# A change to a kernel

A Trainium2 kernel in Tile for eight cores. Each change is traced through the code before it is run; then its result is given, and at the end why.

## The inputs

From the reference program:

~~~python
D_MODEL = 1024
BATCH = 1
SEQ = 512
DEPTH = 1
CHUNK = 64
N_META = 16
HEAD_DIM = 64
N_Q_HEADS = 8
N_KV_HEADS = 2
Q_PER_KV = N_Q_HEADS // N_KV_HEADS
ATTN_WIDTH = N_Q_HEADS * HEAD_DIM
KV_WIDTH = N_KV_HEADS * HEAD_DIM
WINDOW = 128
WINDOW_CHUNKS = WINDOW // CHUNK
LRU_WIDTH = D_MODEL // 2
LRU_BLOCKS = 8
LRU_BLOCK = LRU_WIDTH // LRU_BLOCKS
CONV_WIDTH = 4
LRU_C = 8.0
MIX_WIDTH = ATTN_WIDTH + LRU_WIDTH
IN_WIDTH = ATTN_WIDTH + 2 * KV_WIDTH + 2 * LRU_WIDTH
D_FF = 2816
EPS = 1e-6
ATTN_SCALE = HEAD_DIM ** -0.5
NEG_INF = -1e30
kernel_name = "hymba_rglru_swa_sink_macaron"
_drawn_inputs = setup_float32
def setup_float32(seed: int = 0) -> dict:
    key = jax.random.key(0)
    ks = jax.random.split(key, 26)
    f32 = jnp.float32
    def nrm(k, shape, scale):
        return jax.random.normal(k, shape, f32) * scale
    def gain(k, shape):
        return 1.0 + 0.05 * jax.random.normal(k, shape, f32)
    a0 = jax.random.uniform(ks[14], (DEPTH, LRU_WIDTH), f32, minval=0.9, maxval=0.999)
    sig = a0 ** (1.0 / LRU_C)
    lru_lambda = jnp.log(sig) - jnp.log1p(-sig)
    return {
        "x": nrm(ks[0], (BATCH, SEQ, D_MODEL), 1.0),
        "meta_tokens": nrm(ks[1], (N_META, D_MODEL), 1.0),
        "ffn1_norm": gain(ks[2], (DEPTH, D_MODEL)),
        "ffn1_w_gate": nrm(ks[3], (DEPTH, D_MODEL, D_FF), D_MODEL ** -0.5),
        "ffn1_w_up": nrm(ks[4], (DEPTH, D_MODEL, D_FF), D_MODEL ** -0.5),
        "ffn1_w_down": nrm(ks[5], (DEPTH, D_FF, D_MODEL), D_FF ** -0.5),
        "mix_norm": gain(ks[6], (DEPTH, D_MODEL)),
        "w_in": nrm(ks[7], (DEPTH, D_MODEL, IN_WIDTH), D_MODEL ** -0.5),
        "attn_sinks": nrm(ks[8], (DEPTH, N_Q_HEADS), 1.0),
        "conv_w": nrm(ks[9], (DEPTH, CONV_WIDTH, LRU_WIDTH), CONV_WIDTH ** -0.5),
        "conv_b": nrm(ks[10], (DEPTH, LRU_WIDTH), 0.02),
        "lru_wa": nrm(ks[11], (DEPTH, LRU_BLOCKS, LRU_BLOCK, LRU_BLOCK), LRU_BLOCK ** -0.5),
        "lru_ba": nrm(ks[12], (DEPTH, LRU_BLOCKS, LRU_BLOCK), 0.02),
        "lru_wx": nrm(ks[13], (DEPTH, LRU_BLOCKS, LRU_BLOCK, LRU_BLOCK), LRU_BLOCK ** -0.5),
        "lru_bx": nrm(ks[15], (DEPTH, LRU_BLOCKS, LRU_BLOCK), 0.02),
        "lru_lambda": lru_lambda,
        "attn_out_norm": gain(ks[16], (DEPTH, ATTN_WIDTH)),
        "lru_out_norm": gain(ks[17], (DEPTH, LRU_WIDTH)),
        "w_out": nrm(ks[18], (DEPTH, MIX_WIDTH, D_MODEL), MIX_WIDTH ** -0.5),
        "ffn2_norm": gain(ks[19], (DEPTH, D_MODEL)),
        "ffn2_w_gate": nrm(ks[20], (DEPTH, D_MODEL, D_FF), D_MODEL ** -0.5),
        "ffn2_w_up": nrm(ks[21], (DEPTH, D_MODEL, D_FF), D_MODEL ** -0.5),
        "ffn2_w_down": nrm(ks[22], (DEPTH, D_FF, D_MODEL), D_FF ** -0.5),
        "final_norm": gain(ks[23], (D_MODEL,)),
    }
def setup_float32(seed=0):
    import zlib
    import numpy as np
    out = dict(_drawn_inputs(seed))
    spreads = {}
    factors = {'attn_sinks': 8.0, 'lru_ba': 8.0, 'lru_bx': 8.0, 'ffn2_norm': 3.917}
    for name, (base, spread) in spreads.items():
        noise = np.random.default_rng([zlib.crc32(name.encode()), seed]).standard_normal(out[name].shape)
        drawn = base * np.exp(spread * noise) if base else spread * noise
        out[name] = __import__('jax').numpy.asarray(drawn.astype(out[name].dtype))
    for name, factor in factors.items():
        out[name] = (out[name] * factor).astype(out[name].dtype)
    return out
def setup_inputs():
    return {k: jnp.asarray(v).astype(jnp.bfloat16) for k, v in setup_float32(0).items()}
~~~

## The kernel

This version passes the check below. Parts that the changes do not touch are left out, as marked.

~~~python
import math
from concourse import mybir
import concourse.bass as bass
from concourse.masks import make_identity
BF = mybir.dt.bfloat16
F = mybir.dt.float32
A = mybir.AluOpType
AF = mybir.ActivationFunctionType
AX = mybir.AxisListType
G8 = [list(range(8))]
EPS = 1e-6
FS = (128, 128, 96)
HW = (272, 256)
LN_EXP = "natural_log_exp_and_others"
def input_shard_spec():
    C = ("core_a", "core_b", "hbm")
    return {
        "ffn1_w_gate": (None, None, C),
        "ffn1_w_up": (None, None, C),
        "ffn1_w_down": (None, C, None),
        "ffn2_w_gate": (None, None, C),
        "ffn2_w_up": (None, None, C),
        "ffn2_w_down": (None, C, None),
    }
def kernel(tc, ins, outs):
    nc = tc.nc
    out = outs[0]
    V, S, P, T, Q = nc.vector, nc.scalar, nc.gpsimd, nc.tensor, nc.sync
    x, meta = ins["x"], ins["meta_tokens"]
    with tc.sbuf_pool(name="sb", bufs=1) as sb, \
# ... lines 31 to 33 left out
        with tc.manual_schedule():
            def bank(name, dt=F, n=512):
                return pp.tile([128, n], dt, name=name, tag="b")
            def dep(a, b, why="order"):
                tc.add_manual_dep(a.ins, b.ins.name, mybir.DependencyInfo(mybir.DependencyClass.Sync, mybir.DependencyReason.DATA), reason=why)
            bigs = []
            def big(out_, in_, after=None):
                i = Q.dma_start(out=out_, in_=in_)
                if len(bigs) >= 3:
                    dep(i, bigs[-3])
                if after is not None:
                    dep(i, after)
                bigs.append(i)
                return i
            S.preload_act_table_set(LN_EXP)
            zer = sb.tile([128, 180], BF, name="zer")
            V.memset(zer[:], 0.0)
            ones = sb.tile([128, 128], BF, name="ones")
            V.memset(ones[:], 1.0)
            hA_ = ph.tile([128, 512], F, name="hA", tag="hA")
            hB_ = ph.tile([128, 512], F, name="hB", tag="hB")
            hT = [t[:, 0:332].rearrange("p (c r) -> p c r", c=4) for t in (hA_, hB_)]
            def hcol(c):
                return hT[c // 4][:, c % 4, :]
            def warm2(n):
                t = bank("wm")
                for _ in range(n):
                    T.matmul(t[:, 0:180], ones[:], zer[:], start=True, stop=True)
            def warm(n, fresh=False, after=None):
                for k in range(n):
                    m = T.matmul(hA_[:, 332:512], ones[:], zer[:], start=fresh, stop=fresh, skip_group_check=True)
                    if after is not None and k == 0:
                        dep(m, after)
            xn = [sb.tile([128, 2, 1024], BF, name=f"xn{i}", tag=f"u{i}") for i in range(2)]
            xb = {3: xn[0][:, 0, :], 2: xn[0][:, 1, :], 1: xn[1][:, 0, :], 0: xn[1][:, 1, :]}
            xv = x[0, :, :].rearrange("(s b t) d -> b s t d", s=8, b=4)
            mn = sb.tile([16, 1024], BF, name="mn")
            par = sb.tile([52, 128], BF, name="par")
            wg1 = sb.tile([128, 8, 352], BF, name="wg1", tag="wg")
            wu1 = sb.tile([128, 8, 352], BF, name="wu1", tag="wu")
            wd1 = sb.tile([128, 3, 1024], BF, name="wd1", tag="wd1")
            Q.dma_start(out=xb[3], in_=xv[3])
            Q.dma_start(out=xb[2], in_=xv[2])
            S.dma_start(out=mn[:], in_=meta[:, :])
            S.dma_start(out=par[0:8, :], in_=ins["ffn1_norm"][0, :].rearrange("(r p) -> r p", p=128))
            for w_, nm_ in ((wg1, "ffn1_w_gate"), (wu1, "ffn1_w_up")):
                for i in range(2):
                    Q.dma_start(out=w_[:, 4 * i:4 * i + 4, :],
                                in_=ins[nm_][0, 512 * i:512 * i + 512, :].rearrange("(k p) f -> p k f", p=128))
            Q.dma_start(out=xb[1], in_=xv[1])
            Q.dma_start(out=xb[0], in_=xv[0])
            Q.dma_start(out=wd1[:, 0:2, :], in_=ins["ffn1_w_down"][0, 0:256, :].rearrange("(k p) f -> p k f", p=128))
            Q.dma_start(out=wd1[0:96, 2, :], in_=ins["ffn1_w_down"][0, 256:352, :])
            ident = sb.tile([128, 128], BF, name="ident")
            make_identity(nc, ident[:])
            epst = sb.tile([128, 1], F, name="epst")
            V.memset(epst[:], EPS)
            ssx = sb.tile([128, 5], F, name="ssx")
            V.memset(ssx[:], 0.0)
            tiny = sb.tile([128, 1], F, name="tiny")
            V.memset(tiny[:], -1.2e-7)
            den = sb.tile([128, 4], F, name="den")
            ssf = sb.tile([128, 2], F, name="ssf")
            sel16 = sb.tile([128, 16], BF, name="sel16")
            self_ = sb.tile([128, 16], F, name="self_")
            V.tensor_reduce(out=self_[:], in_=ident[:].rearrange("p (r m) -> p m r", r=8), axis=AX.X, op=A.add)
            V.tensor_scalar(out=sel16[:], in0=self_[:], scalar1=0.5, scalar2=None, op0=A.mult)
            selB = sb.tile([128, 2, 32], BF, name="selB")
            V.memset(selB[:], 0.0)
            for b in range(2):
                V.tensor_copy(out=selB[:, b, 16 * b:16 * b + 16], in_=sel16[:])
            gsel = sb.tile([128, 4, 32], F, name="gsel")
            gself = sb.tile([128, 32], F, name="gself")
            V.tensor_reduce(out=gself[:], in_=ident[:].rearrange("p (q m) -> p m q", q=4), axis=AX.X, op=A.add)
            V.tensor_copy(out=gsel[:], in_=gself[:].unsqueeze(1).to_broadcast([128, 4, 32]))
            id2 = sb.tile([128, 64], BF, name="id2")
            V.tensor_tensor(out=id2[:], in0=ident[:, 0:64], in1=ident[:, 64:128], op=A.add)
            sel3 = sb.tile([24, 3], BF, name="sel3")
            sel3f = sb.tile([24, 3], F, name="sel3f")
            V.tensor_reduce(out=sel3f[:], in_=ident[0:24, 0:24].rearrange("p (r m) -> p m r", r=8), axis=AX.X, op=A.add)
            V.tensor_scalar(out=sel3[:], in0=sel3f[:], scalar1=0.5, scalar2=None, op0=A.mult)
            ind = sb.tile([4, 332], BF, name="ind")
            V.tensor_copy(out=ind[:].rearrange("p (b r) -> p b r", b=4), in_=ident[0:4, 0:4].unsqueeze(2).to_broadcast([4, 4, 83]))
            V.memset(den[:], 0.0)
            V.memset(ssf[:], 0.0)
            xl = sb.tile([120, 1024], BF, name="xl")
            P.memset(xl[64:96, :], 0.0)
            qb = sb.tile([128, 4, 128], BF, name="qb")
            P.memset(qb[:], 0.0)
            xt = sb.tile([128, 4, 86], BF, name="xt")
            P.memset(xt[:, :, 0:3], 0.0)
            b0 = sb.tile([128, 4, 64], F, name="b0")
            P.memset(b0[:], 0.0)
            d0 = sb.tile([128, 4, 9], F, name="d0")
# ... lines 128 to 135 left out
            rx = sb.tile([128, 5], F, name="rx")
            xnT = sb.tile([128, 8, 528], BF, name="xnT")
            g1 = sb.tile([128, 8], F, name="g1")
            def sumsq(col, src, n, eng):
                junk = wk.tile([128, 1024], BF, name="junk", bufs=2)
                if eng is S:
                    S.activation(out=junk[0:n], in_=src, func=AF.Square, accum_out=ssx[0:n, col:col + 1])
                else:
                    V.scalar_tensor_tensor(out=junk[0:n], in0=src, scalar=1.0, in1=src, op0=A.mult, op1=A.mult,
                                           accum_out=ssx[0:n, col:col + 1])
            def rstd(c0, c1):
                S.activation(out=rx[:, c0:c1], in_=ssx[:, c0:c1], func=AF.Ln, bias=epst[:], scale=1.0 / 1024)
                S.activation(out=rx[:, c0:c1], in_=rx[:, c0:c1], func=AF.Exp, scale=-0.5)
            def diag(col, n):
                dg = wk.tile([128, 128], BF, name="dg", bufs=5)
                V.tensor_scalar(out=dg[0:n, 0:n], in0=ident[0:n, 0:n], scalar1=rx[0:n, col:col + 1], scalar2=None, op0=A.mult)
                return dg
            def xmm(b, dg):
                ts = []
                for h in range(2):
                    t = bank("xt")
                    for c in range(4):
                        T.matmul(t[:, 128 * c:128 * c + 128], xb[b][:, 512 * h + 128 * c:512 * h + 128 * c + 128], dg[:],
                                 start=(c == 0), stop=(c == 3))
                    ts.append(t)
                return ts
            def xev(b, ts, h):
                c0 = 16 + 128 * (3 - b)
                t = ts[h]
                if h == 0:
                    V.tensor_tensor(out=xnT[:, 0:4, c0:c0 + 128], in0=t[:].rearrange("p (c r) -> p c r", c=4),
                                    in1=g1[:, 0:4].unsqueeze(2).to_broadcast([128, 4, 128]), op=A.mult)
                else:
                    for c in range(4):
                        S.activation(out=xnT[:, 4 + c, c0:c0 + 128], in_=t[:, 128 * c:128 * c + 128], func=AF.Copy,
                                     scale=g1[:, 4 + c:5 + c])
            warm(28, True)
            pg = bank("pg", BF, 64)
            T.transpose(pg[:, 0:8], par[0:8, :], ident[0:8, 0:8])
            sumsq(0, xb[3], 128, S)
            rstd(0, 1)
            d3 = wk.tile([128, 128], BF, name="dg", bufs=5)
            S.activation(out=d3[:], in_=ident[:], func=AF.Copy, scale=rx[:, 0:1])
            sumsq(1, mn[:], 16, V)
            V.tensor_copy(out=g1[:], in_=pg[:, 0:8])
            sumsq(2, xb[2], 128, V)
            rstd(1, 3)
            t3 = xmm(3, d3)
            warm(12, True)
            xev(3, t3, 0)
            dm, d2 = diag(1, 16), diag(2, 128)
# ... lines 187 to 191 left out
            V.tensor_tensor(out=xnT[:, :, 0:16], in0=tm[:, 0:128].rearrange("p (c r) -> p c r", c=8),
                            in1=g1[:].unsqueeze(2).to_broadcast([128, 8, 16]), op=A.mult)
            xev(2, t2, 0)
            xev(2, t2, 1)
            sumsq(3, xb[1], 128, S)
            sumsq(4, xb[0], 128, V)
            rstd(3, 5)
            d1_, d0_ = diag(3, 128), diag(4, 128)
            pid = V.partition_id()
            mtab = sb.tile([128, 8], BF, name="mtab")
            V.memset(mtab[:], 0.0)
            V.memset(mtab[:, 0:1], -1e30 / 128)
            mrow = sb.tile([128, 128], BF, name="mrow")
            V.memset(mrow[:], 1.0)
            msel = sb.tile([128, 1], F, name="msel")
            V.tensor_copy(out=msel[:], in_=mtab[:, bass.ds(pid, 1)])
            V.tensor_scalar(out=mrow[:], in0=mrow[:], scalar1=msel[:], scalar2=None, op0=A.mult)
            rsel = sb.tile([120, 83], BF, name="rsel")
            V.memset(rsel[:], 0.0)
# ... lines 211 to 213 left out
            wqs = [sb.tile([128, 4, 512], BF, name=f"wqs{i}", tag=f"u{i}") for i in range(2)]
            wr = sb.tile([128, 8, 1280], BF, name="wr")
# ... lines 216 to 225 left out
            cb = sb.tile([4, 128], BF, name="cb")
            ba = sb.tile([4, 128], BF, name="ba")
            bx = sb.tile([4, 128], BF, name="bx")
# ... lines 229 to 231 left out
            wab = sb.tile([128, 4, 128], BF, name="wab")
            wxb = sb.tile([128, 4, 128], BF, name="wxb")
# ... lines 234 to 239 left out
            snk_b = sb.tile([128, 4], BF, name="snk_b")
            for h in range(2):
                P.dma_start(out=snk_b[64 * h:64 * h + 64, :], in_=ins["attn_sinks"][0, 4 * h:4 * h + 4].partition_broadcast(64))
            gfin = sb.tile([128, 256], BF, name="gfin")
            for q in range(4):
                P.dma_start(out=gfin[32 * q:32 * q + 32, :], in_=ins["final_norm"][256 * q:256 * q + 256].partition_broadcast(32))
            act1 = sb.tile([128, 3, 528], BF, name="act1")
            actm = sb.tile([128, 3, 40], BF, name="actm")
            pm = sb.tile([40, 1024], BF, name="pm")
            pb = [sb.tile([128, 1024], BF, name=f"pb{b}", tag=f"pb{b}") for b in range(4)]
            rm = sb.tile([128, 1024], BF, name="rm")
            rh = sb.tile([24, 1024], BF, name="rh")
            rb = [sb.tile([128, 1024], BF, name=f"rb{b}", tag=f"rb{b}") for b in range(4)]
            def mm_half(w_, ts, mv, width):
                for k in range(8):
                    for f in range(3):
                        n = FS[f]
                        T.matmul(ts[f][0:n, 0:width], w_[:, k, 128 * f:128 * f + n], mv(k), start=(k == 0), stop=(k == 7),
                                 skip_group_check=True)
            def glu(f, gs, us, dst, width):
                n = FS[f]
                sg = wk.tile([128, 272], F, name="sg")
                S.activation(out=sg[0:n, 0:width], in_=gs[f][0:n, 0:width], func=AF.Silu)
                V.tensor_tensor(out=dst, in0=us[f][0:n, 0:width], in1=sg[0:n, 0:width], op=A.mult)
            def down(act_ap, wd, m, dst, split=False):
                for c0, c1, e in ((0, 512, V), (512, 768, S), (768, 1024, V)) if split else ((0, 512, V), (512, 1024, S)):
                    t = bank("dn")
                    for f in range(3):
                        n = FS[f]
                        T.matmul(t[0:m, 0:c1 - c0], act_ap(f)[0:n], wd[0:n, f, c0:c1], start=(f == 0), stop=(f == 2))
                    if e is V:
                        ev = V.tensor_copy(out=dst[0:m, c0:c1], in_=t[0:m, 0:c1 - c0])
                    else:
                        S.copy(out=dst[0:m, c0:c1], in_=t[0:m, 0:c1 - c0])
                return ev
            def mmf(w_, t, f, mv, width):
                n = FS[f]
                for k in range(8):
                    T.matmul(t[0:n, 0:width], w_[:, k, 128 * f:128 * f + n], mv(k), start=(k == 0), stop=(k == 7))
# ... lines 279 to 282 left out
            dgc = sb.tile([128, 16, 128], BF, name="dgc")
            us = []
            def glu0(f):
                n = FS[f]
                glu(f, gs, us, act1[0:n, f, 0:272], 272)
                V.tensor_copy(out=actm[0:n, f, 0:16], in_=act1[0:n, f, 0:16])
                V.tensor_copy(out=actm[0:n, f, 16:40].rearrange("p (s j) -> p s j", s=8),
                              in_=act1[0:n, f, 0:128].rearrange("p (s t) -> p s t", s=8)[:, :, 13:16])
# ... lines 291 to 304 left out
            par_sb = sb.tile([128, 52], F, name="par_sb")
# ... lines 306 to 315 left out
            nsnk = sb.tile([128, 4], F, name="nsnk")
            V.tensor_scalar(out=nsnk[:], in0=snk_b[:], scalar1=-1.0, scalar2=None, op0=A.mult)
            wq = [sb.tile([128, 4, 512], BF, name=f"wq{i}", tag=f"w{i}") for i in range(2)]
            def fold_win(k):
                V.tensor_scalar(out=wr[:, k, :], in0=wr[:, k, :], scalar1=gmix[:, k:k + 1], scalar2=None, op0=A.mult)
            def fold_wq(k):
                V.tensor_scalar(out=wq[k // 4][:, k % 4, :].rearrange("p (j h d) -> p j h d", j=4, h=2),
                                in0=wqs[k // 4][:, k % 4, :].rearrange("p (h j d) -> p j h d", h=2, j=4),
                                scalar1=gmix[:, k:k + 1], scalar2=0.125, op0=A.mult, op1=A.mult)
            wo = sb.tile([128, 8, 1024], BF, name="wo")
            def fold_wo(k):
                g_ = ga[:, k:k + 1] if k < 4 else gl[:, k - 4:k - 3]
                V.tensor_scalar(out=wo[:, k, :], in0=wo[:, k, :], scalar1=g_, scalar2=None, op0=A.mult)
            for k in range(4):
                fold_win(k)
            with tc.collective(replica_groups=G8, shared_outs=[rm[:], rh[:]] + [r[:] for r in rb], sems=6) as cc:
                def send1(b):
                    i2 = cc.remote_dma_broadcast_einops(rb[b][:], pb[b][:], remote_sem=cc.sems[2 + b], rearrange="R (S p) f -> S (R p) f")
                    cc.wait_inc(cc.sems[2 + b], i2, acquire=[rb[b][:]])
                def blk(b):
                    return lambda f: act1[:, f, 16 + 128 * (3 - b):144 + 128 * (3 - b)]
                def hsum(b):
                    for c in range(8):
                        T.matmul(hcol(c)[:, 16 * b:16 * b + 16], rb[b][:, 128 * c:128 * c + 128], sel16[:],
                                 start=False, stop=(b == 0 and c % 4 == 3), skip_group_check=True)
# ... lines 341 to 366 left out
                wg2 = sb.tile([128, 8, 352], BF, name="wg2", tag="wg")
                wu2 = sb.tile([128, 8, 352], BF, name="wu2", tag="wu")
                wd2 = sb.tile([128, 3, 1024], BF, name="wd2", tag="wd2")
# ... lines 370 to 400 left out
                sp = sb.tile([128, 4], F, name="sp")
                spm = sb.tile([128, 4], F, name="spm")
# ... lines 403 to 408 left out
            hb = sb.tile([128, 8, 83], BF, name="hb")
            sq = sb.tile([128, 8, 83], BF, name="sq")
# ... lines 411 to 416 left out
            def xproj(b):
                for c in range(8):
                    T.matmul(xpv[:, b, :], wr[:, c, 256 + 128 * b:384 + 128 * b], hb[:, c, :],
                             start=(b == 0 and c == 0), stop=(b == 3 and c == 7), skip_group_check=True)
# ... lines 421 to 431 left out
            r1 = sb.tile([128, 83], F, name="r1")
            S.activation(out=r1[:], in_=ssb[:, 0:83], func=AF.Ln, bias=epst[:], scale=1.0 / 1024)
            S.activation(out=r1[:], in_=r1[:], func=AF.Exp, scale=-0.5)
            kt = sb.tile([128, 83], BF, name="kt")
            vt = sb.tile([83, 128], BF, name="vt")
            r1n = sb.tile([83, 1], F, name="r1n")
            r1q = sb.tile([128, 1], F, name="r1q")
            rj = sb.tile([128, 83], F, name="rj")
            kAll = sb.tile([128, 8, 64], BF, name="kAll")
            vAll = sb.tile([64, 8, 128], BF, name="vAll")
            cAll = sb.tile([128, 8, 8], F, name="cAll")
            cs_ = sb.tile([128, 8], F, name="cs_")
            with tc.collective(replica_groups=G8, shared_outs=[kAll[:], vAll[:], cAll[:]], sems=3) as cc:
# ... lines 445 to 455 left out
                kpr = sb.tile([128, 64], BF, name="kpr")
                vpr = sb.tile([80, 128], BF, name="vpr")
# ... lines 458 to 470 left out
                xc = sb.tile([128, 4, 83], BF, name="xc")
# ... lines 472 to 481 left out
                nm = sb.tile([128, 4], F, name="nm")
                pr = sb.tile([128, 4, 144], BF, name="pr")
                es = sb.tile([128, 4], F, name="es")
# ... lines 485 to 491 left out
                for i in range(2):
                    t = bank("sp")
                    tv = t[:, 0:288].rearrange("p (j r) -> p j r", j=2)
                    for jj in range(2):
                        j = 2 * i + jj
                        T.matmul(tv[:, jj, 64:144], qb[:, j, :], kt[:, 0:80], start=(jj == 0), stop=False, skip_group_check=True)
                    T.matmul(tv[:, :, 0:64], ones[:], mrow[:], start=False, stop=False, skip_group_check=True)
                    for jj in range(2):
                        j = 2 * i + jj
                        T.matmul(tv[:, jj, 0:64], qb[:, j, :], kpr[:], start=False, stop=(jj == 1), skip_group_check=True)
                    sps.append(tv)
                for c in range(8):
                    T.matmul(kv[0:83, 128:256], hb[:, c, :], wr[:, c, 128:256], start=False, stop=(c == 7), skip_group_check=True)
                vt_i = lambda: V.tensor_scalar(out=vt[:], in0=kv[0:83, 128:256], scalar1=r1n[:], scalar2=None, op0=A.mult)
                gp = bank("gp")
                gpv = gp[:, 0:256].rearrange("p (b r) -> p b r", b=4)
                for b in range(4):
                    for c in range(8):
                        T.matmul(gpv[:, b, :], wr[:, c, 768 + 128 * b:896 + 128 * b], hb[:, c, 0:64],
                                 start=(b == 0 and c == 0), stop=(b == 3 and c == 7), skip_group_check=True)
                for i in range(2):
                    V.tensor_reduce(out=nm[:, 2 * i:2 * i + 2], in_=sps[i], axis=AX.X, op=A.max, negate=True)
                tr = sb.tile([128, 4, 83], F, name="tr")
                ti = sb.tile([128, 4, 83], F, name="ti")
                la = sb.tile([128, 4, 83], F, name="la")
                aa = sb.tile([128, 4, 83], F, name="aa")
                e2 = sb.tile([128, 4, 83], F, name="e2")
                uu = sb.tile([128, 4, 83], F, name="uu")
                def pexp(j):
                    S.activation(out=pr[:, j, :], in_=sps[j // 2][:, j % 2, :], func=AF.Exp, bias=nm[:, j:j + 1], scale=r1q[:],
                                 accum_out=den[:, j:j + 1])
                S.activation(out=tr[:], in_=rps[0], func=AF.Exp, scale=-1.0)
                S.activation(out=tr[:], in_=tr[:], func=AF.Ln, bias=1.0)
                S.activation(out=ti[:], in_=rps[1], func=AF.Exp, scale=-1.0)
                S.activation(out=tr[:], in_=tr[:], func=AF.Exp, scale=-1.0)
                la_i = V.tensor_tensor(out=la[:], in0=tr[:], in1=sp[:].unsqueeze(2).to_broadcast([128, 4, 83]), op=A.mult)
                V.scalar_tensor_tensor(out=nm[:], in0=nm[:], scalar=r1q[:], in1=nsnk[:], op0=A.mult, op1=A.min)
                V.tensor_tensor(out=es[:], in0=nm[:], in1=nsnk[:], op=A.subtract)
                vt_i()
                i1 = cc.remote_dma_broadcast_einops(vAll[:], vt[0:64, :], remote_sem=cc.sems[1], repeat="R p f -> S p R f")
                cc.wait_inc(cc.sems[1], i1, acquire=[vAll[:]])
                warm(18, after=la_i)
                S.activation(out=ti[:], in_=ti[:], func=AF.Ln, bias=1.0)
                S.activation(out=aa[:], in_=la[:], func=AF.Exp)
                S.activation(out=e2[:], in_=la[:], func=AF.Exp, scale=2.0, bias=tiny[:])
                S.activation(out=ti[:], in_=ti[:], func=AF.Exp, scale=-1.0)
                S.activation(out=e2[:], in_=e2[:], func=AF.Ln, scale=-1.0, bias=1.0)
                su_i = S.activation(out=e2[:], in_=e2[:], func=AF.Exp, scale=0.5)
                gt = sb.tile([128, 4, 64], F, name="gt")
                gw = sb.tile([128, 4, 64], F, name="gw")
                V.tensor_tensor(out=gt[:], in0=gpv, in1=r1[:, 0:64].unsqueeze(1).to_broadcast([128, 4, 64]), op=A.mult)
                P.tensor_tensor(out=gw[:], in0=gt[:], in1=gt[:], op=A.mult)
                P.tensor_scalar(out=gw[:], in0=gw[:], scalar1=0.044715, scalar2=1.0, op0=A.mult, op1=A.add)
                P.tensor_tensor(out=gw[:], in0=gw[:], in1=gt[:], op=A.mult)
                ac = sb.tile([128, 4, 64], F, name="ac")
                ao = sb.tile([128, 4, 64], F, name="ao")
                V.tensor_copy(out=b0[:, :, 0:1], in_=aa[:, :, 19:20])
                V.memset(aa[:, :, 0:1], 0.0)
                V.memset(aa[:, :, 19:20], 0.0)
                V.tensor_copy(out=ao[:], in_=aa[:, :, 19:83])
                V.tensor_tensor(out=uu[:], in0=ti[:], in1=xc[:], op=A.mult)
                V.tensor_tensor_scan(out=ac[:].rearrange("p b t -> p (b t)"), data0=ao[:].rearrange("p b t -> p (b t)"),
                                     data1=b0[:].rearrange("p b t -> p (b t)"), initial=0.0, op0=A.mult, op1=A.add)
                V.tensor_tensor(out=uu[:], in0=uu[:], in1=e2[:], op=A.mult)
                d1 = sb.tile([128, 4, 9], F, name="d1")
                hh = sb.tile([128, 4, 83], F, name="hh")
                V.tensor_tensor_scan(out=hh[:].rearrange("p b t -> p (b t)"), data0=aa[:].rearrange("p b t -> p (b t)"),
                                     data1=uu[:].rearrange("p b t -> p (b t)"), initial=0.0, op0=A.mult, op1=A.add)
                V.tensor_copy(out=cs_[:, 0:4].unsqueeze(2), in_=ac[:, :, 63:64])
                cs_i = V.tensor_copy(out=cs_[:, 4:8].unsqueeze(2), in_=hh[:, :, 82:83])
                i0 = cc.remote_dma_broadcast_einops(cAll[:], cs_[:], remote_sem=cc.sems[2], repeat="R p f -> S p R f")
                cc.wait_inc(cc.sems[2], i0, acquire=[cAll[:]])
                big(w2[1][0][:, 4:8, :], w2[1][1][:, 4:8, :], after=cs_i)
                big(wd2[:, 0:2, :], ins["ffn2_w_down"][0, 0:256, :].rearrange("(k p) f -> p k f", p=128), after=cs_i)
                big(wd2[0:96, 2, :], ins["ffn2_w_down"][0, 256:352, :], after=cs_i)
                V.tensor_copy(out=d1[:, :, 0:1], in_=hh[:, :, 15:16])
                V.tensor_copy(out=vpr[0:64, :], in_=vAll[:, bass.ds(pidv, 1), :].rearrange("p o f -> p (o f)"))
                S.activation(out=es[:], in_=es[:], func=AF.Exp)
                warm(34, after=su_i)
                for j in range(4):
                    pexp(j)
                S.activation(out=gw[:], in_=gw[:], func=AF.Exp, scale=-2.0 * math.sqrt(2.0 / math.pi))
                S.activation(out=gw[:], in_=gw[:], func=AF.Ln, bias=1.0)
                S.activation(out=gw[:], in_=gw[:], func=AF.Exp, scale=-1.0)
            V.tensor_tensor(out=den[:], in0=den[:], in1=es[:], op=A.add)
            V.reciprocal(out=den[:], in_=den[:])
            for j in range(4):
                V.tensor_scalar(out=pr[:, j, :], in0=pr[:, j, :], scalar1=den[:, j:j + 1], scalar2=None, op0=A.mult)
            t1 = [bank("t1a", BF, 512), bank("t1b", BF, 512)]
            pt = [sb.tile([80, 512], BF, name=f"pt{a}") for a in range(2)]
            for k in range(8):
                P.tensor_scalar(out=wu2[:, k, :], in0=wu2[:, k, :], scalar1=g2[:, k:k + 1], scalar2=None, op0=A.mult)
            for j in range(4):
                for a in range(2):
                    T.transpose(t1[a][0:80, 128 * j:128 * j + 128], pr[:, j, 64 - 64 * a:144 - 64 * a], ident[:])
            S.copy(out=pt[0][:], in_=t1[0][0:80, :])
            V.tensor_copy(out=d0[:, :, 1:9], in_=cAll[:, :, 0:4].rearrange("p r b -> p b r"))
            V.tensor_copy(out=d1[:, :, 1:9], in_=cAll[:, :, 4:8].rearrange("p r b -> p b r"))
            cc_ = sb.tile([128, 4, 9], F, name="cc_")
            V.tensor_tensor_scan(out=cc_[:].rearrange("p b t -> p (b t)"), data0=d0[:].rearrange("p b t -> p (b t)"),
                                 data1=d1[:].rearrange("p b t -> p (b t)"), initial=0.0, op0=A.mult, op1=A.add)
            car = sb.tile([128, 4], F, name="car")
            V.tensor_copy(out=car[:].unsqueeze(2), in_=cc_[:, :, bass.ds(pid, 1)])
            V.tensor_copy(out=pt[1][:], in_=t1[1][0:80, :])
            yl = sb.tile([128, 4, 64], F, name="yl")
            V.tensor_tensor(out=yl[:], in0=ac[:], in1=car[:].unsqueeze(2).to_broadcast([128, 4, 64]), op=A.mult)
            V.tensor_tensor(out=gt[:], in0=gw[:], in1=gt[:], op=A.mult)
            V.tensor_tensor(out=yl[:], in0=yl[:], in1=hh[:, :, 19:83], op=A.add)
            V.tensor_tensor(out=yl[:], in0=yl[:], in1=gt[:], op=A.mult)
            warm2(6)
            yp = bank("yp")
            T.matmul(yp[:], vt[0:80, :], pt[0][:], start=True, stop=False)
            T.matmul(yp[:], vpr[:], pt[1][:], start=False, stop=True)
            ypv = yp[:].rearrange("p (j h q) -> p j h q", j=4, h=2)
            sqa = sb.tile([128, 4, 64], BF, name="sqa")
            for h in range(2):
                ps = slice(64 * h, 64 * h + 64)
                S.activation(out=sqa[ps], in_=ypv[ps, :, h, :], func=AF.Square)
            warm2(6)
            ssa = bank("ssa")
            for j in range(4):
                T.matmul(ssa[:, 0:64], ones[:], sqa[:, j, :], start=(j == 0), stop=(j == 3))
            sql = sb.tile([128, 4, 64], BF, name="sql")
            ra = sb.tile([128, 64], F, name="ra")
            S.activation(out=ra[:], in_=ssa[:, 0:64], func=AF.Ln, bias=epst[:], scale=1.0 / 512)
            S.activation(out=ra[:], in_=ra[:], func=AF.Exp, scale=-0.5)
            S.activation(out=sql[:], in_=yl[:], func=AF.Square)
            ya = sb.tile([128, 4, 64], BF, name="ya")
            for h in range(2):
                ps = slice(64 * h, 64 * h + 64)
                V.tensor_tensor(out=ya[ps], in0=ypv[ps, :, h, :], in1=ra[ps].unsqueeze(1).to_broadcast([64, 4, 64]), op=A.mult)
            def wout(k0, y, last):
                for c in range(8):
                    for k in range(4):
                        T.matmul(hcol(c)[:, 0:64], wo[:, k0 + k, 128 * c:128 * c + 128], y[:, k, :],
                                 start=False, stop=(last and k == 3 and c % 4 == 3), skip_group_check=True)
            for k in range(6, 8):
                fold_wo(k)
            for k in range(8):
                V.tensor_scalar(out=wg2[:, k, :], in0=wg2[:, k, :], scalar1=g2[:, k:k + 1], scalar2=None, op0=A.mult)
            ssl = bank("ssl")
            for j in range(4):
                T.matmul(ssl[:, 0:64], ones[:], sql[:, j, :], start=(j == 0), stop=(j == 3))
            warm2(4)
            wout(0, ya, False)
            rl = sb.tile([128, 64], F, name="rl")
            S.activation(out=rl[:], in_=ssl[:, 0:64], func=AF.Ln, bias=epst[:], scale=1.0 / 512)
            S.activation(out=rl[:], in_=rl[:], func=AF.Exp, scale=-0.5)
            yb = sb.tile([128, 4, 64], BF, name="yb")
            V.tensor_tensor(out=yb[:], in0=yl[:], in1=rl[:].unsqueeze(1).to_broadcast([128, 4, 64]), op=A.mult)
            warm2(4)
            wout(4, yb, True)
            T0 = (32, 0)
            h2a = [sb.tile([128, 8, 8, 32], BF, name=f"h2a{i}", tag=f"u{i}") for i in range(2)]
            oA = [sb.tile([128, 8, 256], BF, name=f"oA{i}", tag=f"w{i}") for i in range(2)]
            hi = [sb.tile([128, 8, 32], BF, name=f"hi{i}") for i in range(2)]
            lo = [sb.tile([128, 8, 32], BF, name=f"lo{i}") for i in range(2)]
            sq2 = sb.tile([128, 8, 64], BF, name="sq2")
            r2 = sb.tile([128, 64], F, name="r2")
            r2A = sb.tile([128, 8, 64], F, name="r2A")
            for i in range(2):
                cs = slice(4 * i, 4 * i + 4)
                S.copy(out=hi[0][:, cs, :], in_=hT[i][:, :, 32:64])
                V.tensor_copy(out=hi[1][:, cs, :], in_=hT[i][:, :, 0:32])
                S.activation(out=sq2[:, cs, :], in_=hT[i][:, :, 0:64], func=AF.Square)
            ss2 = bank("ss2")
            for c in range(8):
                T.matmul(ss2[:, 0:64], ones[:], sq2[:, c, :], start=(c == 0), stop=(c == 7))
            S.activation(out=r2[:], in_=ss2[:, 0:64], func=AF.Ln, bias=epst[:], scale=1.0 / 1024)
            S.activation(out=r2[:], in_=r2[:], func=AF.Exp, scale=-0.5)
            rc = [sb.tile([128, 1024], BF, name=f"rc{b}", tag=f"rb{b}") for b in range(4)]
            pc = [sb.tile([128, 1024], BF, name=f"pc{b}", tag=f"pb{b}") for b in range(4)]
            act2 = sb.tile([128, 3, 512], BF, name="act2")
            rf = sb.tile([128, 2], F, name="rf")
            ot = [sb.tile([128, 256], BF, name=f"ot{g}") for g in range(2)]
            S.preload_act_table(AF.Silu)
            with tc.collective(replica_groups=G8, shared_outs=[h[:] for h in h2a] + [r2A[:]] + [r[:] for r in rc] + [o[:] for o in oA], sems=9) as cc:
                def sendh(i):
                    i0 = cc.remote_dma_broadcast_einops(h2a[i][:], hi[i][:], remote_sem=cc.sems[i], repeat="R p c f -> S p R c f")
                    cc.wait_inc(cc.sems[i], i0, acquire=[h2a[i][:]])
                sendh(0)
# ... lines 673 to 675 left out
                for g in range(2):
                    for i in range(2):
                        cs = slice(4 * i, 4 * i + 4)
                        V.tensor_tensor(out=lo[g][:, cs, :], in0=hT[i][:, :, T0[g]:T0[g] + 32], in1=hi[g][:, cs, :], op=A.subtract)
                warm2(16)
                fp_ = ph.tile([128, 512], F, name="fp", tag="hA")
                fp = fp_[:].rearrange("p (g f) -> p g f", g=2)
                for g in range(2):
                    for c in range(8):
                        q = c // 2
                        t = fp[32 * q:32 * q + 32, g, 128 * (c % 2):128 * (c % 2) + 128]
                        T.matmul(t, hi[g][:, c, :], ident[:], start=(g == 0 and c % 2 == 0), stop=False, skip_group_check=True)
                        T.matmul(t, lo[g][:, c, :], ident[:], start=False, stop=False, skip_group_check=True)
                def mv2(i):
                    return lambda k: h2a[i][:, :, k, :].rearrange("p s (b t) -> p b s t", b=2)
                def send2(b):
                    i2 = cc.remote_dma_broadcast_einops(rc[b][:], pc[b][:], remote_sem=cc.sems[2 + b], rearrange="R (S p) f -> S (R p) f")
                    cc.wait_inc(cc.sems[2 + b], i2, acquire=[rc[b][:]])
                def blk2(b):
                    return lambda f: act2[:, f, 128 * ((b + 2) % 4):128 * ((b + 2) % 4) + 128]
                def fsum(b, g):
                    for q in range(4):
                        T.matmul(fp[32 * q:32 * q + 32, g, :], selB[:, b % 2, :], rc[b][:, 256 * q:256 * q + 256],
                                 start=False, stop=(g == 1 and b == 0), skip_group_check=True)
                def final(g):
                    junk = wk.tile([128, 256], BF, name="fjunk")
                    S.activation(out=junk[:], in_=fp[:, g, :], func=AF.Square, accum_out=ssf[:, g:g + 1])
                    t = bank("fs")
                    T.matmul(t[:, 0:1], gsel[:].rearrange("p a m -> p (a m)"), ssf[:, g:g + 1], start=True, stop=True)
                    S.activation(out=rf[:, g:g + 1], in_=t[:, 0:1], func=AF.Ln, bias=epst[:], scale=1.0 / 1024)
                    S.activation(out=rf[:, g:g + 1], in_=rf[:, g:g + 1], func=AF.Exp, scale=-0.5)
                    V.scalar_tensor_tensor(out=ot[g][:], in0=fp[:, g, :], scalar=rf[:, g:g + 1], in1=gfin[:], op0=A.mult, op1=A.mult)
                    i3 = cc.remote_dma_broadcast_einops(oA[g][:], ot[g][:], remote_sem=cc.sems[6 + g], repeat="R p f -> S p R f")
                    cc.wait_inc(cc.sems[6 + g], i3, acquire=[oA[g][:]])
                def gate2(f, i, gs):
                    n = FS[f]
                    rv = r2A[0:n, :, T0[i]:T0[i] + 32].rearrange("p s (b t) -> p b s t", b=2)
                    v4 = lambda t: t.rearrange("p (b s t) -> p b s t", b=2, s=8)
                    sg = wk.tile([128, 256], F, name="sg2", bufs=6)
                    V.tensor_tensor(out=v4(sg[0:n, :]), in0=v4(gs[f][0:n, 0:256]), in1=rv, op=A.mult)
                    S.activation(out=sg[0:n, :], in_=sg[0:n, :], func=AF.Silu)
                    P.tensor_tensor(out=v4(sg[0:n, :]), in0=v4(sg[0:n, :]), in1=rv, op=A.mult)
                    return sg
                def up2(f, i, us, sg):
                    n = FS[f]
                    V.tensor_tensor(out=act2[0:n, f, 256 * i:256 * i + 256], in0=us[f][0:n, 0:256], in1=sg[0:n, :], op=A.mult)
                gs, us, sgs = [], [], []
                for f in range(3):
                    gs.append(bank("g2p"))
                    mmf(wg2, gs[f], f, mv2(0), 256)
                    sgs.append(gate2(f, 0, gs))
                for f in range(3):
# ... lines 728 to 758 left out
~~~

## The check

Each version is built for the chip and then run in the instruction-level simulator with its race detector on. The run must end, and the outputs must be finite and agree with the reference within bounds. A version can fail by a data race, a semaphore race, a deadlock, NaN or inf, wrong values, a read of memory that it has not written, or a refusal by the build. The simulator fills memory that was never written with NaN and refuses most reads of bytes that still belong to an earlier tile. Tile gives a tile its slot at its first write; tiles of one tag take their slots in the order in which the code first writes them, while other ready work may be reordered; a deadlock over slots is found when the kernel is built.

## Change 1, to the kernel above

~~~diff
--- before.py
+++ after.py
@@ -91,7 +91,7 @@
             ssx = sb.tile([128, 5], F, name="ssx")
             V.memset(ssx[:], 0.0)
             tiny = sb.tile([128, 1], F, name="tiny")
-            V.memset(tiny[:], -1.2e-7)
+            V.memset(tiny[:], 1.0 + 1.2e-7)
             den = sb.tile([128, 4], F, name="den")
             ssf = sb.tile([128, 2], F, name="ssf")
             sel16 = sb.tile([128, 16], BF, name="sel16")
@@ -169,16 +169,17 @@
                     for c in range(4):
                         S.activation(out=xnT[:, 4 + c, c0:c0 + 128], in_=t[:, 128 * c:128 * c + 128], func=AF.Copy,
                                      scale=g1[:, 4 + c:5 + c])
-            warm(28, True)
+            warm(20, True)
             pg = bank("pg", BF, 64)
             T.transpose(pg[:, 0:8], par[0:8, :], ident[0:8, 0:8])
+            warm(8, True)
             sumsq(0, xb[3], 128, S)
             rstd(0, 1)
             d3 = wk.tile([128, 128], BF, name="dg", bufs=5)
             S.activation(out=d3[:], in_=ident[:], func=AF.Copy, scale=rx[:, 0:1])
             sumsq(1, mn[:], 16, V)
+            sumsq(2, xb[2], 128, V)
             V.tensor_copy(out=g1[:], in_=pg[:, 0:8])
-            sumsq(2, xb[2], 128, V)
             rstd(1, 3)
             t3 = xmm(3, d3)
             warm(12, True)
@@ -262,7 +263,7 @@
                 S.activation(out=sg[0:n, 0:width], in_=gs[f][0:n, 0:width], func=AF.Silu)
                 V.tensor_tensor(out=dst, in0=us[f][0:n, 0:width], in1=sg[0:n, 0:width], op=A.mult)
             def down(act_ap, wd, m, dst, split=False):
-                for c0, c1, e in ((0, 512, V), (512, 768, S), (768, 1024, V)) if split else ((0, 512, V), (512, 1024, S)):
+                for c0, c1, e in ((0, 512, V), (512, 768, S), (768, 1024, S)) if split else ((0, 512, V), (512, 1024, S)):
                     t = bank("dn")
                     for f in range(3):
                         n = FS[f]
@@ -533,12 +534,13 @@
                 warm(18, after=la_i)
                 S.activation(out=ti[:], in_=ti[:], func=AF.Ln, bias=1.0)
                 S.activation(out=aa[:], in_=la[:], func=AF.Exp)
-                S.activation(out=e2[:], in_=la[:], func=AF.Exp, scale=2.0, bias=tiny[:])
                 S.activation(out=ti[:], in_=ti[:], func=AF.Exp, scale=-1.0)
-                S.activation(out=e2[:], in_=e2[:], func=AF.Ln, scale=-1.0, bias=1.0)
+                pexp(0)
+                S.activation(out=e2[:], in_=e2[:], func=AF.Ln, scale=-1.0, bias=tiny[:])
                 su_i = S.activation(out=e2[:], in_=e2[:], func=AF.Exp, scale=0.5)
                 gt = sb.tile([128, 4, 64], F, name="gt")
                 gw = sb.tile([128, 4, 64], F, name="gw")
+                V.tensor_tensor(out=e2[:], in0=aa[:], in1=aa[:], op=A.mult)
                 V.tensor_tensor(out=gt[:], in0=gpv, in1=r1[:, 0:64].unsqueeze(1).to_broadcast([128, 4, 64]), op=A.mult)
                 P.tensor_tensor(out=gw[:], in0=gt[:], in1=gt[:], op=A.mult)
                 P.tensor_scalar(out=gw[:], in0=gw[:], scalar1=0.044715, scalar2=1.0, op0=A.mult, op1=A.add)
@@ -567,8 +569,8 @@
                 V.tensor_copy(out=d1[:, :, 0:1], in_=hh[:, :, 15:16])
                 V.tensor_copy(out=vpr[0:64, :], in_=vAll[:, bass.ds(pidv, 1), :].rearrange("p o f -> p (o f)"))
                 S.activation(out=es[:], in_=es[:], func=AF.Exp)
-                warm(34, after=su_i)
-                for j in range(4):
+                warm(22, after=su_i)
+                for j in range(1, 4):
                     pexp(j)
                 S.activation(out=gw[:], in_=gw[:], func=AF.Exp, scale=-2.0 * math.sqrt(2.0 / math.pi))
                 S.activation(out=gw[:], in_=gw[:], func=AF.Ln, bias=1.0)
@@ -579,7 +581,7 @@
                 V.tensor_scalar(out=pr[:, j, :], in0=pr[:, j, :], scalar1=den[:, j:j + 1], scalar2=None, op0=A.mult)
             t1 = [bank("t1a", BF, 512), bank("t1b", BF, 512)]
             pt = [sb.tile([80, 512], BF, name=f"pt{a}") for a in range(2)]
-            for k in range(8):
+            for k in range(6):
                 P.tensor_scalar(out=wu2[:, k, :], in0=wu2[:, k, :], scalar1=g2[:, k:k + 1], scalar2=None, op0=A.mult)
             for j in range(4):
                 for a in range(2):
@@ -598,15 +600,18 @@
             V.tensor_tensor(out=gt[:], in0=gw[:], in1=gt[:], op=A.mult)
             V.tensor_tensor(out=yl[:], in0=yl[:], in1=hh[:, :, 19:83], op=A.add)
             V.tensor_tensor(out=yl[:], in0=yl[:], in1=gt[:], op=A.mult)
+            for k in range(6, 8):
+                fold_wo(k)
             warm2(6)
             yp = bank("yp")
-            T.matmul(yp[:], vt[0:80, :], pt[0][:], start=True, stop=False)
-            T.matmul(yp[:], vpr[:], pt[1][:], start=False, stop=True)
-            ypv = yp[:].rearrange("p (j h q) -> p j h q", j=4, h=2)
+            for a, v_ in ((0, vt), (1, vpr)):
+                for h in range(2):
+                    T.matmul(yp[64 * h:64 * h + 64, 0:256], v_[0:80, 64 * h:64 * h + 64],
+                             pt[a][:].rearrange("p (j h q) -> p j h q", j=4, h=2)[:, :, h, :],
+                             start=(a == 0), stop=(a == 1), skip_group_check=True)
+            ypv = yp[:, 0:256].rearrange("p (j q) -> p j q", j=4)
             sqa = sb.tile([128, 4, 64], BF, name="sqa")
-            for h in range(2):
-                ps = slice(64 * h, 64 * h + 64)
-                S.activation(out=sqa[ps], in_=ypv[ps, :, h, :], func=AF.Square)
+            S.activation(out=sqa[:], in_=ypv, func=AF.Square)
             warm2(6)
             ssa = bank("ssa")
             for j in range(4):
@@ -617,18 +622,12 @@
             S.activation(out=ra[:], in_=ra[:], func=AF.Exp, scale=-0.5)
             S.activation(out=sql[:], in_=yl[:], func=AF.Square)
             ya = sb.tile([128, 4, 64], BF, name="ya")
-            for h in range(2):
-                ps = slice(64 * h, 64 * h + 64)
-                V.tensor_tensor(out=ya[ps], in0=ypv[ps, :, h, :], in1=ra[ps].unsqueeze(1).to_broadcast([64, 4, 64]), op=A.mult)
+            V.tensor_tensor(out=ya[:], in0=ypv, in1=ra[:].unsqueeze(1).to_broadcast([128, 4, 64]), op=A.mult)
             def wout(k0, y, last):
                 for c in range(8):
                     for k in range(4):
                         T.matmul(hcol(c)[:, 0:64], wo[:, k0 + k, 128 * c:128 * c + 128], y[:, k, :],
                                  start=False, stop=(last and k == 3 and c % 4 == 3), skip_group_check=True)
-            for k in range(6, 8):
-                fold_wo(k)
-            for k in range(8):
-                V.tensor_scalar(out=wg2[:, k, :], in0=wg2[:, k, :], scalar1=g2[:, k:k + 1], scalar2=None, op0=A.mult)
             ssl = bank("ssl")
             for j in range(4):
                 T.matmul(ssl[:, 0:64], ones[:], sql[:, j, :], start=(j == 0), stop=(j == 3))
@@ -639,6 +638,10 @@
             S.activation(out=rl[:], in_=rl[:], func=AF.Exp, scale=-0.5)
             yb = sb.tile([128, 4, 64], BF, name="yb")
             V.tensor_tensor(out=yb[:], in0=yl[:], in1=rl[:].unsqueeze(1).to_broadcast([128, 4, 64]), op=A.mult)
+            for k in range(8):
+                V.tensor_scalar(out=wg2[:, k, :], in0=wg2[:, k, :], scalar1=g2[:, k:k + 1], scalar2=None, op0=A.mult)
+            for k in range(6, 8):
+                V.tensor_scalar(out=wu2[:, k, :], in0=wu2[:, k, :], scalar1=g2[:, k:k + 1], scalar2=None, op0=A.mult)
             warm2(4)
             wout(4, yb, True)
             T0 = (32, 0)
@@ -651,9 +654,14 @@
             r2A = sb.tile([128, 8, 64], F, name="r2A")
             for i in range(2):
                 cs = slice(4 * i, 4 * i + 4)
-                S.copy(out=hi[0][:, cs, :], in_=hT[i][:, :, 32:64])
-                V.tensor_copy(out=hi[1][:, cs, :], in_=hT[i][:, :, 0:32])
-                S.activation(out=sq2[:, cs, :], in_=hT[i][:, :, 0:64], func=AF.Square)
+                if i == 0:
+                    S.copy(out=hi[0][:, cs, :], in_=hT[i][:, :, 32:64])
+                    S.copy(out=hi[1][:, cs, :], in_=hT[i][:, :, 0:32])
+                else:
+                    V.tensor_copy(out=hi[0][:, cs, :], in_=hT[i][:, :, 32:64])
+                    V.tensor_copy(out=hi[1][:, cs, :], in_=hT[i][:, :, 0:32])
+                for g in range(2):
+                    S.activation(out=sq2[:, cs, T0[g]:T0[g] + 32], in_=hi[g][:, cs, :], func=AF.Square)
             ss2 = bank("ss2")
             for c in range(8):
                 T.matmul(ss2[:, 0:64], ones[:], sq2[:, c, :], start=(c == 0), stop=(c == 7))
@@ -677,7 +685,6 @@
                     for i in range(2):
                         cs = slice(4 * i, 4 * i + 4)
                         V.tensor_tensor(out=lo[g][:, cs, :], in0=hT[i][:, :, T0[g]:T0[g] + 32], in1=hi[g][:, cs, :], op=A.subtract)
-                warm2(16)
                 fp_ = ph.tile([128, 512], F, name="fp", tag="hA")
                 fp = fp_[:].rearrange("p (g f) -> p g f", g=2)
                 for g in range(2):
@@ -686,6 +693,7 @@
                         t = fp[32 * q:32 * q + 32, g, 128 * (c % 2):128 * (c % 2) + 128]
                         T.matmul(t, hi[g][:, c, :], ident[:], start=(g == 0 and c % 2 == 0), stop=False, skip_group_check=True)
                         T.matmul(t, lo[g][:, c, :], ident[:], start=False, stop=False, skip_group_check=True)
+                warm2(8)
                 def mv2(i):
                     return lambda k: h2a[i][:, :, k, :].rearrange("p s (b t) -> p b s t", b=2)
                 def send2(b):
~~~

### Trace

1. The hunks in order.
- `tiny` ([128,1] F) is filled with 1.0 + 1.2e-7 instead of -1.2e-7.
- `warm(28, True)` becomes 20 before the `pg` transpose and 8 after. `sumsq(2, …)` now precedes the copy of `g1`.
- `down` with `split=True` evacuates columns 768:1024 on ScalarE instead of VectorE.
- RG-LRU hunk: the `Exp` that wrote `e2` from `la` is removed. `pexp(0)` is added. The `Ln` on `e2` takes `bias=tiny[:]`. A VectorE product `aa*aa` into `e2` is added further down.
- `warm(34)` becomes 22, and the `pexp` loop covers 1 to 3.
- The `wu2` fold on GpSimd covers k 0 to 5. k 6 and 7 move to VectorE after `yb`, with the `wg2` folds. `fold_wo(6..7)` moves up.
- `yp` is made by four 64-partition matmuls in 256 columns. `ypv`, `sqa` and `ya` follow the new layout.
- `hi` copies are split by i across ScalarE and VectorE. `sq2` is squared from `hi`.
- `warm2(16)` goes, and `warm2(8)` is added after the `fp` matmuls.

2. `tiny`. Its printed reader was `S.activation(out=e2[:], in_=la[:], func=AF.Exp, scale=2.0, bias=tiny[:])`, which is removed. The new printed reader is the `Ln`. The value 1.0 + 1.2e-7 rounds in fp32 to 1 + 2^-23, about 1.00000012, so 1.00000012 - a² stays above zero even at a² = 1. The constant is sound for its new use, provided a² is in `e2` at that point. That is left to step 5.

3. Prologue. Does `warm(8, True)` disturb anything? It writes `hA_[:, 332:512]` with start set, which clears the written bits of hA's bank. No `hcol` group is open in the printed lines by then, and `warm(12, True)` later does the same clear. `sumsq(2)` writes `ssx` column 2, and `rstd(1, 3)` reads columns 1 and 2 after both writes. `g1` is still written before `xev(3, t3, 0)` reads it. Nothing changes in value.

4. `down`. With split, the trips are (0,512,V), (512,768,S), (768,1024,S). `ev` is assigned in the first trip only, so the function returns the copy of columns 0:512 instead of the last one. Is it always bound? Yes, trip one is V in both tuples. Callers that use the return value are left out. If it is an argument to `after` or `warm`, it adds an order edge; the data dependencies on `dst` come from the tiles themselves. No fault follows from printed lines.

5. `e2`. The tile is made by `e2 = sb.tile([128, 4, 83], F, name="e2")`. Who writes it before the first read? In the order of the code after the change:
- `aa` = Exp(`la`) on ScalarE.
- `ti` = Exp(-`ti`) on ScalarE.
- `pexp(0)`.
- `S.activation(out=e2[:], in_=e2[:], func=AF.Ln, scale=-1.0, bias=tiny[:])`.
- `su_i`: Exp(0.5·`e2`) into `e2`.
- `gt` and `gw` tiles are declared.
- `V.tensor_tensor(out=e2[:], in0=aa[:], in1=aa[:], op=A.mult)`.

The product stands below both ScalarE instructions. Could VectorE run it first, since it is on another queue? Dependencies are recorded as the instructions are traced. The `Ln` is traced first, so its read of `e2` finds no writer. The product is recorded as a write after the `Ln` and `su_i` accesses, and must wait for them. The order is therefore `Ln`, `su_i`, product on every schedule.

6. What does `Ln` read? `e2` has its own name in pool `sb` with bufs=1, so no rotation brings it earlier content under that name. The removed `Exp` was the only printed writer ahead of it. The left-out ranges in this part of the kernel lie above the `e2` tile() call, so no unseen line between the call and the `Ln` can write it. All 4·83 = 332 fp32 columns on 128 partitions are read with no write. They hold the simulator's NaN fill. A slot given at the first write is given by this very instruction, which also reads it.

7. What would follow if the read were let through? `Ln` of NaN gives NaN, and `su_i` keeps it. The product then overwrites `e2` with a², and `V.tensor_tensor(out=uu[:], in0=uu[:], in1=e2[:], op=A.mult)` multiplies by a² instead of sqrt(1 - a²). The NaN would thus not reach the output, but `uu`, `hh`, `cs_` and `yl` would be wrong. This is met after the read of step 6.

8. `pexp(0)` early. It reads `sps[0]`, `nm`, `r1q` and writes `pr[:, 0, :]` and `den[:, 0:1]`. `nm` gets its final value from `V.scalar_tensor_tensor(out=nm[:], …)` above. The loop from 1 covers the other three columns, and `den` is summed afterwards. Correct.

9. `aa*aa` against the memsets. `V.memset(aa[:, :, 0:1], 0.0)` and the one on column 19 come later on VectorE, so the product takes unmasked `aa`. No fault there.

10. `yp`. For h=0 the output is partitions 0:64, for h=1 64:128, each 256 columns. The stationary operand is `v_[0:80, 64h:64h+64]`; `vt` has 83 rows and `vpr` 80. Moving data `pt[a]` is [80, 4, 64] with j stepping 128. Does the second `start` wipe the first half? The Trainium skill's PSUM page says a first matmul clears bits only over the bank and the 32-partition quadrants it writes, so quadrants 2-3 do not touch 0-1. `ypv` p = (h, d) with (j, q) free matches the old `ypv[ps, :, h, :]`. `sqa` and `ya` read the full 256 columns, all written.

11. Folds. `wu2` k 0 to 5 on GpSimd and 6 to 7 on VectorE cover eight once each, and `wg2` keeps all eight. `fold_wo(6)` and `(7)` precede `wout(4, yb, True)`, which reads `wo[:, 4..7]`. All precede the `mmf` uses.

12. `hi` and `sq2`. T0 = (32, 0): `hi[0]` holds columns 32:64 and its square goes to `sq2` 32:64; `hi[1]` goes to 0:32. All 64 columns and both i are covered before `ss2`. Squaring the bf16 copy changes rounding only. `warm2(8)` takes a `b` bank of its own, apart from `fp`'s hA, so the open `fp` group is untouched.

13. Weighing. The unwritten read of `e2` by the `Ln` is certain on every schedule, because no edge can put the later product before it, and it comes before the wrong `uu` of step 7. The forecast is a failure by a read of never-written memory. NaN arising from that read is the second way it could be named, and wrong values the third.

Verdict before the run: it reads memory that it has not written, or goes out of bounds (chance of passing: 2 in 100).

### Result

The version read memory that it had not written, or went out of bounds.

~~~text
concourse.bass_interp.WorkerFailure: Worker process crashed during simulation: 1 (exit code 1), 2 (exit code 1), 3 (exit code 1), 4 (exit code 1), 5 (exit code 1), 6 (exit code 1), 7 (exit code 1), 8 (exit code 1)
Worker 1 raised RuntimeError: Attempt to read data for sbuf tensor e2_943 (id: 114) accessed memory that's uninitialized
(The other workers' errors are in this exception's `raised`, and on stderr.)
~~~

## Trying a fix

Steps 5 and 6 found this fault. The message's tensor `e2_943` is the tile `e2`, read unwritten by the `Ln` in worker 1; the numbers 943 and 114 are only labels. The product `aa*aa` has to be traced between the `Exp` into `aa` and that `Ln`.

~~~diff
--- before.py
+++ after.py
@@ -535,4 +535,5 @@
                 S.activation(out=ti[:], in_=ti[:], func=AF.Ln, bias=1.0)
                 S.activation(out=aa[:], in_=la[:], func=AF.Exp)
+                V.tensor_tensor(out=e2[:], in0=aa[:], in1=aa[:], op=A.mult)
                 S.activation(out=ti[:], in_=ti[:], func=AF.Exp, scale=-1.0)
                 pexp(0)
@@ -541,5 +542,4 @@
                 gt = sb.tile([128, 4, 64], F, name="gt")
                 gw = sb.tile([128, 4, 64], F, name="gw")
-                V.tensor_tensor(out=e2[:], in0=aa[:], in1=aa[:], op=A.mult)
                 V.tensor_tensor(out=gt[:], in0=gpv, in1=r1[:, 0:64].unsqueeze(1).to_broadcast([128, 4, 64]), op=A.mult)
                 P.tensor_tensor(out=gw[:], in0=gt[:], in1=gt[:], op=A.mult)
~~~

The product now writes all of `e2` before the `Ln` reads it, and `su_i` leaves sqrt(1 - a²) for `uu`, which cures step 7 too. It still precedes the memsets of `aa`. No tile or space is added, and its inputs wait on nothing later, so no cycle arises. The remaining risk is a second fault that the crash hid, in the new `yp` layout or in left-out lines. Chance of passing: 90 in 100.

The patched version passed the check.

The pass confirms that `e2` is written before the `Ln` reads it, and in the simulator nothing else fails; the patched version was not run on a chip. The patch cures the fault. It keeps the removal of the old `Exp` and gives up only the product's later place beside the `gt` work on VectorE. The other hunks, such as the new `yp` layout, passed together and were not tested singly.

## Why change 1 failed

The deciding rule is that Tile tracks accesses in the order in which the code traces them. A write traced after a read must wait for that read, and running on another engine does not let it come first.

Before the change the `Exp` of `la` stood above the `Ln` on ScalarE, so `e2` was always written first.

A chip would be harmed too: the code gives `Ln` leftover bytes, and afterwards `uu` is multiplied by a² instead of sqrt(1 - a²), so the recurrence is wrong whatever those bytes were.

The trace in hindsight. The forecast was right, by the right cause. Step 5 decided it by the code order and the waits, and step 6 completed it with the missing writer; both hold, and so does the count of 332 columns.

Steps 8 and 9 hold as well: `nm` has its final value before `pexp(0)`, and the product, moved up, still comes before the memsets of `aa`.

Step 4 left the callers of `down` open, as they are left out. The failing run settled only the `e2` read; the patched version keeps the other hunks and passes, so those doubts close for the simulator. Step 7's wrong `uu` is absent there, since the product is no longer last.

To carry over. When a change removes, replaces or moves the first writer of a tile, check, whatever engine the new writer runs on, that the new writer stands in the code above the first reader, since a later-traced write waits for the earlier read.
